# A change to a kernel

A Trainium2 kernel in raw Bass. Each change is traced through the code before it is run; then its result is given, and at the end why.

## The inputs

From the reference program:

~~~python
D_MODEL = 1024
BATCH = 1
SEQ = 512
DEPTH = 2
PLE_DIM = 256
FOX_HEADS = 8
FOX_HEAD_DIM = 64
FOX_WIDTH = FOX_HEADS * FOX_HEAD_DIM
HG_HEADS = 4
HG_KEY_DIM = 128
HG_VAL_DIM = 128
HG_WIDTH = HG_HEADS * HG_VAL_DIM
MIX_WIDTH = FOX_WIDTH + HG_WIDTH
IN_COLS = 3 * FOX_WIDTH + FOX_HEADS + 4 * HG_WIDTH
QUERY_BLOCK = 128
HG_CHUNK = 32
PEER_HEADS = 8
PEER_N_KEYS = 128
PEER_N_EXPERTS = PEER_N_KEYS * PEER_N_KEYS
PEER_QUERY_DIM = 256
PEER_HALF_DIM = PEER_QUERY_DIM // 2
PEER_TOPK = 16
PEER_TOKEN_BLOCK = 128
DEEPNORM_ALPHA = (2 * DEPTH) ** 0.25
DEEPNORM_BETA = (8 * DEPTH) ** -0.25
LN_EPS = 1e-5
RMS_EPS = 1e-6
MASK_VALUE = -1e30
LB_FLOOR = 1e-30
kernel_name = 'hybrid_fox_hgrn2_peer_deepnorm'
_drawn_inputs = setup_inputs
def setup_inputs(seed: int = 0) -> dict:
    key = jax.random.key(seed)
    ks = jax.random.split(key, 24)
    def nrm(k, shape, std):
        return std * jax.random.normal(k, shape, jnp.float32)
    beta = DEEPNORM_BETA
    col_scale = jnp.concatenate([
        jnp.ones((2 * FOX_WIDTH,), jnp.float32),
        jnp.full((FOX_WIDTH,), beta, jnp.float32),
        jnp.ones((FOX_HEADS + 2 * HG_WIDTH,), jnp.float32),
        jnp.full((HG_WIDTH,), beta, jnp.float32),
        jnp.ones((HG_WIDTH,), jnp.float32)])
    return {
        'x': nrm(ks[0], (BATCH, SEQ, D_MODEL), 1.0),
        'p': nrm(ks[1], (DEPTH, BATCH, SEQ, PLE_DIM), 1.0),
        'emb_ln_g': 1.0 + nrm(ks[2], (D_MODEL,), 0.02),
        'emb_ln_b': nrm(ks[3], (D_MODEL,), 0.02),
        'w_in': nrm(ks[4], (DEPTH, D_MODEL, IN_COLS), D_MODEL ** -0.5) * col_scale,
        'fox_fb': 1.0 + nrm(ks[5], (DEPTH, FOX_HEADS), 0.5),
        'fox_norm_g': 1.0 + nrm(ks[6], (DEPTH, FOX_WIDTH), 0.02),
        'hg_lb_logits': nrm(ks[7], (DEPTH, HG_HEADS * HG_KEY_DIM), 0.5),
        'hg_norm_g': 1.0 + nrm(ks[8], (DEPTH, HG_WIDTH), 0.02),
        'w_out': nrm(ks[9], (DEPTH, MIX_WIDTH, D_MODEL), beta * MIX_WIDTH ** -0.5),
        'ln1_g': 1.0 + nrm(ks[10], (DEPTH, D_MODEL), 0.02),
        'ln1_b': nrm(ks[11], (DEPTH, D_MODEL), 0.02),
        'peer_wq': nrm(ks[12], (DEPTH, D_MODEL, PEER_HEADS * PEER_QUERY_DIM), D_MODEL ** -0.5),
        'peer_keys': nrm(ks[13], (DEPTH, PEER_HEADS, 2, PEER_N_KEYS, PEER_HALF_DIM), PEER_HALF_DIM ** -0.5),
        'peer_u': nrm(ks[14], (DEPTH, PEER_N_EXPERTS, D_MODEL), D_MODEL ** -0.5),
        'peer_v': nrm(ks[15], (DEPTH, PEER_N_EXPERTS, D_MODEL), beta * PEER_HEADS ** -0.5),
        'ple_gate_w': nrm(ks[16], (DEPTH, D_MODEL, D_MODEL), D_MODEL ** -0.5),
        'ple_w': nrm(ks[17], (DEPTH, PLE_DIM, D_MODEL), beta * PLE_DIM ** -0.5),
        'ln2_g': 1.0 + nrm(ks[18], (DEPTH, D_MODEL), 0.02),
        'ln2_b': nrm(ks[19], (DEPTH, D_MODEL), 0.02),
    }
def setup_inputs(seed=0):
    import zlib
    import numpy as np
    out = dict(_drawn_inputs(seed))
    spreads = {}
    factors = {'fox_norm_g': 5.213, 'hg_norm_g': 7.826}
    for name, (base, spread) in spreads.items():
        noise = np.random.default_rng([zlib.crc32(name.encode()), seed]).standard_normal(out[name].shape)
        drawn = base * np.exp(spread * noise) if base else spread * noise
        out[name] = __import__('jax').numpy.asarray(drawn.astype(out[name].dtype))
    for name, factor in factors.items():
        out[name] = (out[name] * factor).astype(out[name].dtype)
    return out
~~~

## The kernel

This version passes the check below. Parts that the changes do not touch are left out, as marked.

~~~python
from contextlib import ExitStack
import concourse.bass as bass
from concourse import mybir
P = 128
T = 512
D = 1024
NT = T // P
NC = D // P
FH, FD = 8, 64
FW = FH * FD
HH, HD = 4, 128
HW = HH * HD
IN_COLS = 3 * FW + FH + 4 * HW
# ... lines 14 to 18 left out
PANEL = 512
KC = NC // 2
RING = 4
# ... lines 22 to 25 left out
DT = T - P
# ... lines 27 to 30 left out
TURNS = {FIRST_CHUNK - 4: 1, FIRST_CHUNK + 28: 2, FIRST_CHUNK + 60: 3}
EARLY_DOTS = 18
LATE_DOTS = 6
ADDED = [0] * (LATE_DOTS + 1)
for tile_ in range(LATE_DOTS + 1, NK):
    ADDED.append(ADDED[-1] + 1 + (tile_ % 4 == 0 and ADDED[-1] < tile_ - 3))
UBUF, VBUF = 5, 8
URING, VRING = 3, 4
ABANKS, GBANKS, IOTA_BANK = (4, 5, 0), (1, 2), 3
WSLOTS = 4
# ... lines 41 to 46 stand in the diff
LN_SPLIT = 2.0 ** 60
ALU = mybir.AluOpType
ACT = mybir.ActivationFunctionType
F32 = mybir.dt.float32
BF16 = mybir.dt.bfloat16
F32R = mybir.dt.float32r
U32 = mybir.dt.uint32
AX_X = mybir.AxisListType.X
class Signal:
    def __init__(self, sem, per_layer, before=0):
        self.sem, self.per_layer, self.before, self.made = sem, per_layer, before, 0
def build(nc, x, pT, emb_g, emb_b, w_in, fox_fb, fox_g, lbl, hg_g, w_out, ln1_g, ln1_b,
# ... lines 59 to 61 left out
    SCALE = FD ** -0.5
    act_dram = nc.dram_tensor("act_scratch", (DEPTH, UPANELS, P, GROUP * DT), F32).ap()
    gate_dram = nc.dram_tensor("gate_scratch", (DEPTH, BLOCKS, P, NK, TB), F32).ap()
    c0 = 3 * FW + FH
# ... lines 66 to 76 left out
    with ExitStack() as ctx:
        def sb(name, shape, dt=F32):
            return ctx.enter_context(nc.sbuf_tensor(name, shape, dt))
        names = []
        def sig(name, per_layer, before=0):
            s = Signal(ctx.enter_context(nc.semaphore(name)), per_layer, before)
            names.append((name, s))
            return s
        ps = ctx.enter_context(nc.psum_tensor("ps", [P, BANKS, 512], F32))
        h = sb("h", [P, NT, D])
        with ExitStack() as shared:
            hT_hi, hT_lo = (shared.enter_context(nc.sbuf_tensor(n, [P, NC, T], F32R)) for n in ("hT_hi", "hT_lo"))
        rows_mem = sb("rows_mem", [P, VBUF, D])
        panel = sb("panel", [P, 2, KC * PANEL])
        lng = sb("lng", [P, 2, D])
        ng = sb("ng", [P, 2, 512])
        pTs = sb("pTs", [P, 2, T])
        cst = sb("cst", [P, consts.shape[1]])
        cb = sb("cb", [P, 2 * P], BF16)
# ... lines 96 to 100 left out
        with ExitStack() as shared:
            half("below_w", 8192)
            w_hi, w_lo = (half(n, GROUP * DT)[:].rearrange("p (g t) -> p g t", g=GROUP) for n in ("w_hi", "w_lo"))
            half("below_v", 1024)
            v_hi, v_lo = (half(n, VRING * D)[:].rearrange("p (g d) -> p g d", g=VRING) for n in ("v_hi", "v_lo"))
        with ExitStack() as shared:
            half("below_ring2", 12288)
            ring2_hi, ring2_lo = half("ring2_hi", RING * PANEL), half("ring2_lo", RING * PANEL)
        with ExitStack() as shared:
            half("between", 21504)
# ... lines 111 to 119 stand in the diff
        rstd = sb("rstd", [P, NT])
        ident = cst[:, 0:128]
        cmask = cst[:, 128:256]
        iota = cst[:, 256:384]
        level_mask = cst[:, 384:384 + MASKED * P].rearrange("p (l n) -> p l n", n=P)
        reset = cst[:, 384 + MASKED * P:384 + MASKED * P + T]
        zeros = reset[:, 0:1].to_broadcast([P, PANEL])
        ident_b, cmask_b = cb[:, 0:128], cb[:, 128:256]
        def part(at, *shape):
            n = 1
            for s in shape:
                n *= s
            ap = arena[:, at:at + n]
# ... lines 133 to 137 left out
        fqT = part(0, 4, T)
        fkT = part(2048, 4, T)
        fv = part(4096, NT, FW)
        gt = [part(2048 * j, HH, T) for j in range(3)]
        hqT = part(7168, HH, T)
        kT = part(9216, HH, T)
        b = part(11264, HH, T)
        hi = part(13312, NT, HW)
        silu = part(15360, NT, HW)
        qe = part(17408, HH, T)
        kd = part(19456, HH, T)
        mix = part(21504, NT, D)
        pqT = part(0, 2 * PH, T)
# ... lines 151 to 156 left out
        kdT = sb("kdT", [P, 2, P])
# ... lines 158 to 176 left out
        def zed_pieces(hd):
            if hd % 2:
                return [rows_mem[:, 0:2, :].rearrange("p a (l t) -> p (a l) t", t=T),
                        rows_mem[:, 2:4, :].rearrange("p a (l t) -> p (a l) t", t=T)[:, 0:3]]
            return [lng[:].rearrange("p a (l t) -> p (a l) t", t=T),
                    pTs[:], part(6144, 1, T)]
# ... lines 183 to 192 left out
        AT = rows_mem[:, 4, 0:4 * P].rearrange("p (a g n) -> p a g n", a=2, n=P)
        ffw = work[0:FH, 0:3 * T].rearrange("p (a t) -> p a t", a=3)
        negc = ffw[:, 1, :]
        nmax = sb("nmax", [P, 2])
        psum_p = sb("psum_p", [P, 4])
        rinv = sb("rinv", [P, 2])
        smax = sb("smax", [P, 2])
        state = sb("state", [P, HH, HD])
# ... lines 201 to 208 left out
        eblast = sb("eblast", [P, HH * NT])
        ssq = sb("ssq", [P, 16])
        fox_ssq = sb("fox_ssq", [P, NT])
        lb_in = sb("lb_in", [P, DEPTH, HH])
        lb_all = sb("lb_all", [P, DEPTH, HH])
        lb_t = sb("lb_t", [P, 2, HH])
        lb = sb("lb", [P, 2, HH])
        sel_s = sb("sel_s", [P, PH, TOPK])
        sel_u = sb("sel_u", [P, PH, TOPK], U32)
        sel_p = sb("sel_p", [P, PH, TOPK])
        expert = sb("expert", [P, SLOTS])
        table = sb("table", [P, 3, SLOTS])
        gate = table[:, 2, :].rearrange("p (h k) -> p h k", k=TOPK)
        gate_e = sb("gate_e", [P, PH, TOPK])
        gsum = sb("gsum", [P, 2, PH])
# ... lines 224 to 228 left out
        gains_in = sig("gains_in", 32)
        ln1_in = sig("ln1_in", 32)
        ln2_in = sig("ln2_in", 32)
        pT_in = sig("pT_in", 16)
        keys_in = sig("keys_in", 16)
        panel_in = [sig(f"panel_in{s}", 16 * LOADS // 2) for s in range(2)]
        h_ready = sig("h_ready", 2 * NT, NT)
        lb_shift = sig("lb_shift", 0, 1)
        lb_exp = sig("lb_exp", 0, 1)
# ... lines 238 to 244 stand in the diff
        hT_lo_ready = sig("hT_lo_ready", 3 * NC)
        ring_hi_ready = sig("ring_hi_ready", SPLITS)
        ring_lo_ready = sig("ring_lo_ready", SPLITS)
        ring_used = sig("ring_used", SPLITS, RING)
        products = sig("products", 3 * (len(MIXER_PANELS) + len(GATE_PANELS)))
        ff_z = sig("ff_z", 1)
        ff_e = sig("ff_e", 1)
        negc_ready = sig("negc_ready", 1)
        hf_ready = sig("hf_ready", HH)
# ... lines 254 to 264 left out
        NS = FH * NT
        scored = sig("scored", NS)
        nmax_ready = sig("nmax_ready", NS)
        probs_ready = sig("probs_ready", NS)
# ... lines 269 to 272 left out
        NH = HH * NT
# ... lines 274 to 277 left out
        squares = sig("squares", 1 + NH)
        a_done = sig("a_done", NH)
        at_ready = sig("at_ready", MASKED * NH)
# ... lines 281 to 343 left out
            def mark(self, ins, s, n=1):
                ins.then_inc(s.sem, n)
                s.made += n
                return s.made - self.layer * s.per_layer
# ... lines 348 to 358 left out
        table_bank = ps[:, GBANKS[1], :]
        def need_v_lo(pr, j):
            pr.need(v_lo_odd if j % 2 else v_lo_even, j // 2 + 1)
        G_T1 = 0
        G_PROJ = G_T1 + NC
        G_T2 = 0
        G_OUT = G_T2 + NC
        G_T3 = G_OUT + 8
        G_Q = G_T3 + NC
# ... lines 368 to 373 stand in the diff
        def level_bank(half):
            return ps[:, 1 + half, :]
        decay_bank, hg_o_bank = ps[:, 3, :], ps[:, 4, :]
        @block.sync
        def _(sp):
            sp.dma_start(h[:], x.rearrange("(i p) d -> p i d", p=P)).then_inc(x_in.sem, 16)
            sp.dma_start(lb_in[:], lbl).then_inc(lb_loaded.sem, 16)
            for k, a in enumerate((emb_g, emb_b)):
                sp.dma_start(lng[:, k, :], a.partition_broadcast(P)).then_inc(emb_in.sem, 16)
            sp.dma_start(cst[:], consts).then_inc(const_in.sem, 16)
            for layer in range(0, DEPTH):
                pr = Program(sp, layer)
                at = bass.ds(layer, 1)
                def load_panel(k):
                    dst = panel[:, k % 2]
                    if k == 0:
                        src = w_in[at, :, 3 * FW:3 * FW + P].rearrange("l (c p) n -> p (l c) n", p=P)
                        dst = dst[:, 0:NC * P].rearrange("p (c n) -> p c n", n=P)
                    elif k == K_PLE:
                        src = ple_w[at].rearrange("l (c p) n -> p (l c) n", p=P)
                        dst = dst.rearrange("p (c n) -> p c n", n=D)
                    else:
                        j, rows = ((k - 1) // 2, (k - 1) % 2) if k < K_U else ((k - K_GATE) // 2, (k - K_GATE) % 2)
                        w, col = (MIXER_PANELS if k < K_U else GATE_PANELS)[j]
                        src = w[at, rows * KC * P:(rows + 1) * KC * P, col:col + PANEL].rearrange(
# ... lines 399 to 401 left out
                def row(a):
                    return a[at].rearrange("l d -> (l d)").partition_broadcast(P)
# ... lines 404 to 408 left out
                pr.mark(sp.dma_start(ff_bias[:], fox_fb[at].rearrange("l h -> h l")), ff_in, 16)
                load_panel(1)
                for k, a in enumerate((fox_g, hg_g)):
                    pr.mark(sp.dma_start(ng[:, k, :], row(a)), gains_in, 16)
                for k in range(2, K_PLE + 1):
                    if k == 17:
                        sp.wait_ge(a_done.sem, layer * a_done.per_layer + NH)
                        for n, a in enumerate((ln1_g, ln1_b)):
                            pr.mark(sp.dma_start(lng[:, n, :], row(a)), ln1_in, 16)
                        pr.mark(sp.dma_start(pTs[:], pT[at].rearrange("l (c p) t -> p (l c) t", p=P)), pT_in, 16)
                    if k == K_U - 6:
                        sp.wait_ge(h_ready.sem, layer * h_ready.per_layer + h_ready.before + NT)
                        pr.mark(sp.dma_start(keys_s, keysT[at].rearrange("l d a n -> d (l a) n")), keys_in, 16)
# ... lines 422 to 431 left out
                for j in range(NK):
                    if j == 6 * TILE_SLOTS:
                        sp.wait_ge(dotted.sem, layer * dotted.per_layer + SLOTS)
                        for k, a in enumerate((ln2_g, ln2_b)):
# ... lines 436 to 443 left out
        def _(pe):
            pe.wait_ge(const_in.sem, 16)
            pe.wait_ge(casts.sem, casts.before)
            for layer in range(0, DEPTH):
# ... lines 448 to 455 left out
                def turn(src, g0, n, tiles_before=None):
                    o = [take(g0 + c, (hT_lo_ready, n * NC + c + 1)) for c in range(NC)]
                    for i in range(NT):
                        if tiles_before is not None:
                            pe.wait_ge(h_ready.sem, layer * h_ready.per_layer + h_ready.before + tiles_before + i + 1)
                        for c in range(NC):
                            mm = nc.tensor.transpose(o[c][:, i * P:(i + 1) * P], src[:, i, c * P:(c + 1) * P], ident)
# ... lines 463 to 466 left out
                def next_chunk():
                    pe.wait_ge(ring_lo_ready.sem, layer * ring_lo_ready.per_layer + used[0] + 1)
                    at = (used[0] % RING) * PANEL
                    ring = (ring_hi, ring_lo) if used[0] < S_WQ else (ring2_hi, ring2_lo)
                    return [w[:, at:at + PANEL] for w in ring]
                def matmul3(o, lhs, rhs, start, stop):
                    for n, (a, b_) in enumerate(((1, 0), (0, 1), (0, 0))):
# ... lines 474 to 493 left out
                for part_ in range(2):
                    w = next_chunk()
                    for c in range(4):
                        mm = matmul3(o, [x_[:, c * P:(c + 1) * P] for x_ in w],
                                     [x_[:, 4 * part_ + c, :] for x_ in (hT_hi, hT_lo)],
                                     part_ + c == 0, part_ == 1 and c == 3)
                    used[0] += 1
                    pr.mark(mm, ring_used)
                for k in range(7):
                    o4 = []
                    for m in range(4):
                        g += 1
# ... lines 506 to 534 stand in the diff
                    for j in range(i + 1):
                        mm = nc.tensor.matmul(fox_o_bank[:, 0:FD], probsT[:, s % 2, j * P:(j + 1) * P],
                                              fv[:, j, hd * FD:(hd + 1) * FD], start=(j == 0), stop=(j == i))
                    pr.mark(mm, pv_done)
                def level_products(j):
                    hd, i = j // NT, j % NT
                    toks = slice(i * P, (i + 1) * P)
                    pe.wait_ge(z_ready.sem, layer * z_ready.per_layer + hd + 1)
                    if j >= 1:
                        pe.wait_ge(at_ready.sem, layer * at_ready.per_layer + MASKED * j)
# ... lines 545 to 556 left out
                def decay_turn(j):
# ... lines 558 to 561 left out
                    pr.mark(nc.tensor.transpose(decay_bank[:, 0:P], kd[:, hd, i * P:(i + 1) * P], ident), kd_turned)
# ... lines 563 to 574 left out
                        mm = nc.tensor.matmul(hg_o_bank[:, 0:HD], AT[:, j % 2, g, :], vv,
                                              start=(g == 0 and i == 0), stop=(g == 1))
                    pr.mark(mm, o_done)
                def state_update(j):
                    hd, i = j // NT, j % NT
                    up = hd * (NT - 1) + i
                    pe.wait_ge(kdT_ready.sem, layer * kdT_ready.per_layer + up + 1)
                    pr.mark(nc.tensor.matmul(decay_bank[:, 0:HD], kdT[:, up % 2, :], hi[:, i, hd * HD:(hd + 1) * HD],
                                             start=True, stop=True), u_done)
                pe.wait_ge(negc_ready.sem, layer * negc_ready.per_layer + 1)
# ... lines 585 to 612 stand in the diff
                for half in range(2):
                    project([take(G_OUT + 4 * half + i, (pre1, 4 * half + i + 1)) for i in range(NT)], True)
                turn(h, G_T3, 2, 0)
                def query_panel(k):
                    project([take(G_Q + Q_AT[k] + m, ((pq_act, pq_dve)[m % 2], 2 * k + m // 2 + 1)) for m in range(4)],
                            False)
                def key_scores(k):
                    pe.wait_ge(pq_act.sem, layer * pq_act.per_layer + 2 * k + 2)
                    pe.wait_ge(pq_dve.sem, layer * pq_dve.per_layer + 2 * k + 2)
                    for i in range(NT):
# ... lines 623 to 658 left out
                for j in range(NK):
# ... lines 660 to 666 left out
                    for c in range(NC):
                        mm = matmul3(a_bank(j)[:, 0:DT], [x_[:, j % URING, c, :] for x_ in (u_hi, u_lo)],
                                     [x_[:, c, P:T] for x_ in (hT_hi, hT_lo)], c == 0, c == NC - 1)
                    pr.mark(mm, a_full)
                    if j in TURNS:
# ... lines 672 to 677 left out
                        for k in range(3):
                            mm = nc.tensor.transpose(table_bank[:, k * P:(k + 1) * P], table[:, k, :], ident)
# ... lines 680 to 705 left out
        def _(act):
# ... lines 707 to 710 left out
            for layer in range(0, DEPTH):
# ... lines 712 to 742 left out
                def level_exps(hd):
                    act.wait_ge(lev_ready.sem, layer * lev_ready.per_layer + hd + 1)
                    for piece in zed_pieces(hd):
                        last = nc.scalar.activation(piece, piece, ACT.Exp)
                    pr.mark(last, lev_exp)
                level_exps(0)
                act.wait_ge(hdec_ready.sem, layer * hdec_ready.per_layer + 1)
                for k, dst in enumerate((fqT, fkT)):
                    for m in range(4):
# ... lines 752 to 758 stand in the diff
                        act.wait_ge(rinv_ready.sem, layer * rinv_ready.per_layer + s - 1)
                    pr.mark(nc.scalar.activation(probs[:, s % 2, 0:n], fox_s_bank(s)[:, 0:n], ACT.Exp,
# ... lines 761 to 773 stand in the diff
                                                 scale=rinv[:, s % 2:s % 2 + 1]), fox_out)
                def decay_copy(j):
                    hd, i = j // NT, j % NT
                    up = hd * (NT - 1) + i
                    act.wait_ge(kd_turned.sem, layer * kd_turned.per_layer + up + 1)
                    if up >= 2:
                        act.wait_ge(u_done.sem, layer * u_done.per_layer + up - 1)
                    pr.mark(nc.scalar.copy(kdT[:, up % 2, :], decay_bank[:, 0:P]), kdT_ready)
                def hg_copy(j):
                    hd, i = j // NT, j % NT
                    act.wait_ge(o_done.sem, layer * o_done.per_layer + j + 1)
                    cols = mix[:, i, FW + hd * HD:FW + (hd + 1) * HD]
                    pr.mark(nc.scalar.copy(cols, hg_o_bank[:, 0:HD]), o_out)
                    act.wait_ge(o_out.sem, layer * o_out.per_layer + j + 1)
# ... lines 788 to 807 stand in the diff
                act.wait_ge(fox_out.sem, layer * fox_out.per_layer + NS)
                for i in range(NT):
                    last = nc.scalar.activation(hT_lo[:, NT + i, :], mix[:, i, 0:FW], ACT.Square,
                                                accum_out=fox_ssq[:, i:i + 1])
                pr.mark(last, squares)
                root(1, fox_ssq[:])
                root(2, ssq[:])
                turn(G_T2, 1)
                root(3, rstd[:])
# ... lines 817 to 953 left out
        def _(pool):
            pool.wait_ge(const_in.sem, 16)
            pool.sem_inc(ring_used.sem, ring_used.before)
            for layer in range(0, DEPTH):
                pr = Program(pool, layer)
                def split(src, n, e):
                    at = slice(e % RING * PANEL, e % RING * PANEL + PANEL)
                    pool.wait_ge(ring_used.sem, layer * SPLITS + n)
                    r_hi, r_lo = (ring_hi, ring_lo) if e < S_WQ else (ring2_hi, ring2_lo)
                    nc.gpsimd.tensor_tensor(r_hi[:, at], src, zeros, ALU.subtract).then_inc(ring_hi_ready.sem, 1)
                    pool.wait_ge(ring_hi_ready.sem, layer * SPLITS + n)
                    nc.gpsimd.tensor_tensor(r_lo[:, at], src, r_hi[:, at].bitcast(F32),
                                            ALU.subtract).then_inc(ring_lo_ready.sem, 1)
                def split_panels(first, end, k0, n0):
                    for j in range(first, end):
# ... lines 969 to 994 left out
                for j in range(NK):
                    pool.wait_ge(u_hi_ready.sem, layer * u_hi_ready.per_layer + j + 1)
                    pr.mark(nc.gpsimd.tensor_tensor(u_lo[:, j % URING].rearrange("p c n -> p (c n)"), u_tile(j),
                                                    u_hi[:, j % URING].rearrange("p c n -> p (c n)").bitcast(F32),
                                                    ALU.subtract), u_lo_ready)
# ... lines 1000 to 1006 left out
                def v_lo_part(j):
                    if j % 2:
                        pool.wait_ge(v_hi_ready.sem, layer * v_hi_ready.per_layer + j + 1)
                        pr.mark(nc.gpsimd.tensor_tensor(v_lo[:, j % VRING], v_tile(j), v_hi[:, j % VRING].bitcast(F32),
                                                        ALU.subtract), v_lo_odd)
# ... lines 1012 to 1027 left out
        def _(dve):
            before = [0]
            def first(ins):
                ins.then_inc(dve_step.sem, 1)
                before[0] += 1
                dve.wait_ge(dve_step.sem, before[0])
            def norm(src, step, root, signal):
# ... lines 1035 to 1043 left out
                for i in range(NT):
                    last = nc.vector.tensor_scalar(h[:, i, :], src[:, i, :], mv[:, i, 0:1], rstd[:, i:i + 1],
                                                   ALU.subtract, ALU.mult)
# ... lines 1047 to 1054 left out
            first(nc.vector.tensor_copy(lb_t[:, 0, :], lb_in[:, 0, :]))
            for k in range(1, DEPTH):
                first(nc.vector.tensor_tensor(lb_t[:, 0, :], lb_t[:, 0, :], lb_in[:, k, :], ALU.max))
            for k in range(DEPTH):
                last = nc.vector.tensor_tensor(lb_in[:, k, :], lb_in[:, k, :], lb_t[:, 0, :], ALU.subtract)
            last.then_inc(lb_shift.sem, 1)
            dve.wait_ge(lb_exp.sem, 1)
            first(nc.vector.tensor_copy(lb_t[:, 0, :], lb_in[:, 0, :]))
            for k in range(1, DEPTH):
                first(nc.vector.tensor_tensor(lb_t[:, 0, :], lb_t[:, 0, :], lb_in[:, k, :], ALU.add))
            first(nc.vector.reciprocal(lb_t[:, 1, :], lb_t[:, 0, :]))
            for k in range(DEPTH):
                last = nc.vector.tensor_tensor(lb_in[:, k, :], lb_in[:, k, :], lb_t[:, 1, :], ALU.mult)
            first(last)
            first(nc.vector.tensor_copy(lb_all[:, 0, :], lb_in[:, 0, :]))
            for k in range(1, DEPTH):
                first(nc.vector.tensor_tensor(lb_all[:, k, :], lb_all[:, k - 1, :], lb_in[:, k, :], ALU.add))
            first(nc.vector.tensor_copy(lb_t[:, 0, :], lb_in[:, 0, :]))
# ... lines 1073 to 1078 stand in the diff
                ins.then_inc(var_ready.sem, 1)
                dve.wait_ge(root_ready.sem, 1)
            norm(h, first, root0, lambda ins: ins.then_inc(h_ready.sem, 1))
# ... lines 1082 to 1088 stand in the diff
                def step(ins):
                    n = pr.mark(ins, dve_step)
                    dve.wait_ge(dve_step.sem, layer * dve_step.per_layer + dve_step.before + n)
                def root(ins):
                    pr.need(root_ready, pr.mark(ins, var_ready))
                def turn(g0, n):
                    for c in range(NC):
                        dve.wait_ge(hT_hi_ready.sem, layer * hT_hi_ready.per_layer + n * NC + c + 1)
                        pr.mark(nc.vector.tensor_tensor(hT_lo[:, c, :], bank(g0 + c), hT_hi[:, c, :].bitcast(F32),
                                                        ALU.subtract), hT_lo_ready)
# ... lines 1099 to 1104 left out
                step(nc.vector.tensor_scalar(ffw[:, 0, :], bank(G_PROJ)[0:FH, :], ff_bias[:], None, ALU.add))
                pr.mark(nc.vector.scalar_tensor_tensor(out=ffw[:, 1, :], in0=ffw[:, 0, :], scalar=-1.0, in1=ffw[:, 0, :],
                                                       op0=ALU.mult, op1=ALU.min), ff_z)
                for m in range(HH):
                    product(pr, m)
                    pr.mark(nc.vector.tensor_scalar(gt[0][:, m, :], bank(G_PROJ + 1 + m), 80.0, None, ALU.min),
                            hf_ready)
                dve.wait_ge(ff_e.sem, layer * ff_e.per_layer + 1)
                step(nc.vector.scalar_tensor_tensor(out=ffw[:, 2, :], in0=ffw[:, 0, :], scalar=0.0, in1=ffw[:, 1, :],
                                                    op0=ALU.min, op1=ALU.subtract))
                step(nc.vector.memset(ffw[:, 1, :], 1.0))
# ... lines 1116 to 1124 stand in the diff
                for m in range(HH):
                    last = nc.vector.tensor_scalar(kT[:, m, :], kT[:, m, :], lb[:, 1, m:m + 1], None, ALU.mult)
                step(last)
                step(nc.vector.tensor_tensor(gt[0], gt[0], kT, ALU.mult))
                for m in range(HH):
                    last = nc.vector.tensor_scalar(gt[0][:, m, :], gt[0][:, m, :], lb[:, 0, m:m + 1], None, ALU.add)
                step(last)
                nc.vector.tensor_scalar(gt[1], gt[0], 1.0 / LN_SPLIT, None, ALU.max)
                pr.mark(nc.vector.tensor_scalar(gt[2], gt[0], LN_SPLIT, 1.0, ALU.mult, ALU.min), f_ready)
                dve.wait_ge(f_log.sem, layer * f_log.per_layer + 1)
# ... lines 1135 to 1150 left out
                def exponents(hd, levels):
                    if hd >= 2:
                        dve.wait_ge(a_done.sem, layer * a_done.per_layer + NT * (hd - 1))
                    for lev in levels:
# ... lines 1155 to 1157 left out
                        mid = bb[:, :, 0, m - 1:m].to_broadcast([P, T // (2 * m), m])
                        nc.vector.tensor_tensor(dd[:, :, 0, :], mid, bb[:, :, 0, :], ALU.subtract)
                        last = nc.vector.tensor_tensor(dd[:, :, 1, :], bb[:, :, 1, :], mid, ALU.subtract)
# ... lines 1161 to 1171 left out
                        pr.mark(last, z_ready)
                LOW, HIGH = range(1, 5), range(5, LEVELS)
                dve.wait_ge(hdec_ready.sem, layer * hdec_ready.per_layer + 1)
                def values(dst, n):
                    for i in range(NT):
                        product(pr, n + i)
                        pr.mark(nc.vector.tensor_copy(dst[:, i, :], bank(G_PROJ + 1 + n + i)), v_ready)
                exponents(0, LOW)
                values(hi, 12)
                exponents(0, HIGH)
# ... lines 1182 to 1188 stand in the diff
                        dve.wait_ge(nmax_ready.sem, layer * nmax_ready.per_layer + s - 1)
                    step(nc.vector.tensor_reduce(smax[:, s % 2:s % 2 + 1], fox_s_bank(s)[:, 0:n], AX_X, ALU.max))
                    pr.mark(nc.vector.tensor_scalar(nmax[:, s % 2:s % 2 + 1], smax[:, s % 2:s % 2 + 1], -SCALE, None,
                                                    ALU.mult), nmax_ready)
                def fox_sum(s):
                    dve.wait_ge(probs_ready.sem, layer * probs_ready.per_layer + s + 1)
                    if s >= 2:
                        dve.wait_ge(fox_out.sem, layer * fox_out.per_layer + s - 1)
                    pr.mark(nc.vector.reciprocal(rinv[:, s % 2:s % 2 + 1], psum_p[:, s % 2:s % 2 + 1]), rinv_ready)
                def fox_norm():
                    dve.wait_ge(squares.sem, layer * squares.per_layer + 1 + NH)
# ... lines 1200 to 1207 left out
                def masked(j):
# ... lines 1209 to 1211 left out
                    for k in range(3):
                        for g in range(2):
                            at, got, where = AT[:, j % 2, g, :], level_bank(g)[:, k * P:(k + 1) * P], level_mask[:, 3 * g + k, :]
                            if k == 0:
                                pr.mark(nc.vector.tensor_tensor(at, got, where, ALU.mult), at_ready)
                            else:
                                dve.wait_ge(at_ready.sem, layer * at_ready.per_layer + MASKED * j + 2 * k + g - 1)
                                pr.mark(nc.vector.copy_predicated(at, where.bitcast(U32), got), at_ready)
                def carry(j):
# ... lines 1221 to 1224 left out
                        ins = nc.vector.tensor_copy(state[:, hd, :], decay_bank[:, 0:HD])
                    else:
                        dve.wait_ge(state_ready.sem, layer * state_ready.per_layer + up)
                        ins = nc.vector.scalar_tensor_tensor(out=state[:, hd, :], in0=state[:, hd, :],
                                                             scalar=eblast[:, j:j + 1], in1=decay_bank[:, 0:HD],
                                                             op0=ALU.mult, op1=ALU.add)
                    pr.mark(ins, state_ready)
                for j in range(NH + 1):
                    if j < NH:
                        fox_max(2 * j)
# ... lines 1235 to 1242 stand in the diff
                        fox_sum(2 * j)
                        if ahead < HH and turn_ >= 2:
                            times_keys_queries(ahead, (LOW, HIGH)[turn_ - 2])
                    if j >= 1 and (j - 1) % NT < NT - 1:
                        carry(j - 1)
                fox_norm()
                dve.wait_ge(o_out.sem, layer * o_out.per_layer + HH * NT)
                dve.wait_ge(mix_ready.sem, layer * mix_ready.per_layer + 1)
                dve.wait_ge(squares.sem, layer * squares.per_layer + 1 + NH)
                o_hg = mix[:, :, FW:2 * FW]
                root(nc.vector.tensor_scalar(ssq[:], ssq[:], 1.0 / HD, RMS_EPS, ALU.mult, ALU.add))
                step(nc.vector.reciprocal(ssq[:], ssq[:]))
                for i in range(NT):
                    for hd in range(HH):
                        cols = slice(FW + hd * HD, FW + (hd + 1) * HD)
# ... lines 1258 to 1278 left out
                def key_tops(i, q, part_):
                    values = scores(i).rearrange("p (a n) -> p a n", n=NK)
                    tt = top[:, i % 2]
                    first8 = part_ < 3
                    at_ = slice(0, 8) if first8 else slice(8, 16)
                    if part_ == 0:
                        dve.wait_ge(score_sb.sem, layer * score_sb.per_layer + NT * q + i + 1)
                    for a in range(4 * q, 4 * q + 4):
                        if part_ in (0, 3):
                            last = nc.vector.max(tt[:, a, at_], values[:, a, :])
                        elif part_ in (1, 4):
# ... lines 1290 to 1293 left out
                    if part_ == 4:
                        step(nc.vector.tensor_copy(top_i[i % 2][:, 4 * q:4 * q + 4, :], top_u))
                def routing(i, k):
                    ti = top_i[i % 2].rearrange("p (h a) k -> p h a k", a=2)
                    ts = top[:, i % 2].rearrange("p (h a) k -> p h a k", a=2)
                    if k == 5:
                        step(nc.vector.tensor_scalar(ti[:, :, 0, :], ti[:, :, 0, :], float(NK), None, ALU.mult))
                        off = 0
                        for a in range(8):
                            nb = STAIR[a]
                            for src, dst in ((ts, cand_s), (ti, cand_i)):
                                nc.vector.tensor_tensor(dst[:, :, off:off + nb], src[:, :, 1, 0:nb],
                                                        src[:, :, 0, a:a + 1].to_broadcast([P, PH, nb]), ALU.add)
                            off += nb
                        for src, dst in ((ts, cand_s), (ti, cand_i)):
                            last = nc.vector.tensor_tensor(dst[:, :, off:CAND], src[:, :, 0, 8:TOPK],
                                                           src[:, :, 1, 0:1].to_broadcast([P, PH, 8]), ALU.add)
                        step(last)
                    if k in (6, 7):
                        at_ = slice(8 * (k - 6), 8 * (k - 6) + 8)
# ... lines 1314 to 1323 left out
                    if k == 8:
                        pr.need(routed, pr.mark(nc.vector.tensor_copy(sel_p[:], sel_u[:]), routed))
                        pr.mark(nc.vector.tensor_tensor(gate_e[:], sel_s[:], sel_s[:, :, 0:1]
                                                        .to_broadcast([P, PH, TOPK]), ALU.subtract), sel_shift)
                    if 9 <= k < 17:
                        a = k - 9
                        places = iota_ps if i > 1 else iota
                        step(nc.vector.tensor_tensor(
                            pick, places[:, 0:CAND].rearrange("p (o c) -> p o c", o=1).to_broadcast([P, TOPK, CAND]),
                            sel_p[:, a, :].rearrange("p (k o) -> p k o", o=1).to_broadcast([P, TOPK, CAND]),
                            ALU.is_equal))
                        step(nc.vector.tensor_tensor(
                            pick, pick, cand_i[:, a:a + 1, :].to_broadcast([P, TOPK, CAND]), ALU.mult))
# ... lines 1337 to 1347 left out
                    if k == 18:
# ... lines 1349 to 1352 left out
                        last = nc.vector.tensor_tensor(to, gate_e[:], gsum[:, 1, :].rearrange("p (h o) -> p h o", o=1)
                                                       .to_broadcast([P, PH, TOPK]), ALU.mult)
# ... lines 1355 to 1369 left out
                def one_hots(k):
# ... lines 1371 to 1374 left out
                    for n, hot in enumerate((hot1, hot2)):
                        places = tabT[:, n:n + 1, k * CHUNK:(k + 1) * CHUNK].rearrange("p o c -> p c o")
                        last = nc.vector.tensor_tensor(hot[:, k % 2], iota_ps.rearrange("p (o n) -> p o n", o=1)
                                                       .to_broadcast([P, CHUNK, NK]),
                                                       places.to_broadcast([P, CHUNK, NK]), ALU.is_equal)
# ... lines 1380 to 1389 left out
                for q in range(NT):
                    for i in range(2 if q < 3 else 1):
                        for part_ in range(5):
                            key_tops(i, q, part_)
# ... lines 1394 to 1402 left out
                for part_ in range(5):
                    key_tops(1, 3, part_)
# ... lines 1405 to 1408 left out
                for q in range(NT):
                    for part_ in range(5):
                        key_tops(2, q, part_)
                        if part_ == 4 and 12 + q < EARLY_DOTS:
# ... lines 1413 to 1442 left out
                def low_w(j):
                    dve.wait_ge(w_hi_ready.sem, layer * w_hi_ready.per_layer + j + 1)
                    pr.mark(nc.vector.tensor_tensor(w_lo[:, j % GROUP], wact(j // GROUP)[:, j % GROUP],
                                                    w_hi[:, j % GROUP].bitcast(F32), ALU.subtract), w_lo_ready)
                def low_v(j):
                    if j % 2 == 0:
                        dve.wait_ge(v_hi_ready.sem, layer * v_hi_ready.per_layer + j + 1)
                        pr.mark(nc.vector.tensor_tensor(v_lo[:, j % VRING], v_tile(j), v_hi[:, j % VRING].bitcast(F32),
                                                        ALU.subtract), v_lo_even)
# ... lines 1452 to 1508 left out
def constants():
    import numpy as np
    r = np.arange(P)
    ident = np.eye(P)
# ... lines 1513 to 1523 left out
    starts = np.tile((np.arange(T) % P != 0), (P, 1))
    return np.ascontiguousarray(np.concatenate([ident, causal, iota] + levels + [starts], axis=1).astype(np.float32))
def kernel(**inputs):
# ... lines 1527 to 1553 left out
    args["out"] = nc.dram_tensor("out_h", (T, D), F32, kind="ExternalOutput").ap()
    build(nc, **args)
    r = run(nc, [feed], core_ids=[0])
    return r.results[0]["out_h"].reshape(1, T, D)
~~~

## The check

Each version is built for the chip and then run in the instruction-level simulator with its race detector on. The run must end, and the outputs must be finite and agree with the reference within bounds. A version can fail by a data race, a semaphore race, a deadlock, NaN or inf, wrong values, a read of memory that it has not written, or a refusal by the build. The simulator fills memory that was never written with NaN and refuses most reads of bytes that still belong to an earlier tile.

## Change 1, to the kernel above

~~~diff
--- before.py
+++ after.py
@@ -41,6 +41,7 @@
 TILE_SLOTS = 4
 LEVELS = 8
 MASKED = 6
+LOW_ROW = 32
 STAIR = [TOPK // (a + 1) for a in range(TOPK)]
 CAND = sum(STAIR)
 LN_EPS, RMS_EPS, LB_FLOOR, MASK = 1e-5, 1e-6, 1e-30, -1e30
@@ -111,9 +112,9 @@
             ring_hi, ring_lo = half("ring_hi", RING * PANEL), half("ring_lo", RING * PANEL)
         arena = sb("arena", [P, 25600])
         work = sb("work", [P, 2048])
-        negc_hi = sb("negc_hi", [FH, T], F32R)
-        negc_lo = sb("negc_lo", [FH, T], F32R)
-        head_row = sb("head_row", [FH, FH], F32R)
+        negc_parts = sb("negc_parts", [FD + LOW_ROW + FH, T], F32R)
+        negc_hi, negc_lo = ([negc_parts[r:r + FH, :] for r in (at, FD + at)] for at in (0, LOW_ROW))
+        head_row = sb("head_row", [FD + LOW_ROW + FH, FH], F32R)
         ff_bias = sb("ff_bias", [FH, 1])
         stat = sb("stat", [P, NT, 12])
         mv = sb("mv", [P, NT, 2])
@@ -238,7 +239,7 @@
         var_ready = sig("var_ready", 4, 1)
         root_ready = sig("root_ready", 4, 1)
         casts = sig("casts", 0, 3)
-        dve_step = sig("dve_step", 302, 16)
+        dve_step = sig("dve_step", 302, 18)
         act_step = sig("act_step", 1)
         turned = sig("turned", 3 * NC)
         hT_hi_ready = sig("hT_hi_ready", 3 * NC)
@@ -368,6 +369,8 @@
         Q_AT, S_AT = (0, 4, 12, 20), (8, 16, 24, 28)
         def bank(g):
             return ps[:, g % BANKS, :]
+        def head_tile(s):
+            return 2 * (s // (2 * NT)) + s % 2, s // 2 % NT
         def fox_s_bank(s):
             return ps[:, (0, 5)[s % 2], :]
         fox_t_bank, fox_o_bank = ps[:, 6, :], ps[:, 7, :]
@@ -506,29 +509,34 @@
                         o4.append(take(g, [(hf_ready, m + 1), (qk_ready, m + 1), (silu_ready, m + 1), (v_ready, m + 1),
                                            (qk_ready, 5 + m), (qk_ready, 9 + m), (v_ready, 5 + m)][k]))
                     project(o4, k in (2, 3, 6))
-                def fox_scores(s):
-                    hd, i = s // NT, s % NT
+                def fox_scores(j):
+                    i = j % NT
                     n = (i + 1) * P
-                    o = fox_s_bank(s)
-                    if s >= 2:
-                        pe.wait_ge(probs_ready.sem, layer * probs_ready.per_layer + s - 1)
-                    rows_ = slice(FD * (hd % 2), FD * (hd % 2) + FD)
-                    nc.tensor.matmul(o[:, 0:n], fqT[rows_, hd // 2, i * P:(i + 1) * P], fkT[rows_, hd // 2, 0:n],
-                                     start=True, stop=False)
-                    for part_ in (negc_lo, negc_hi):
-                        nc.tensor.matmul(o[:, 0:n], head_row[:, hd:hd + 1].to_broadcast([FH, P]), part_[:, 0:n],
-                                         start=False, stop=False)
-                    pr.mark(nc.tensor.matmul(o[:, n - P:n], ident_b, cmask_b, start=False, stop=True), scored)
+                    if j >= 1:
+                        pe.wait_ge(probs_ready.sem, layer * probs_ready.per_layer + 2 * j)
+                    pieces = [(0, n)] if n <= 2 * P else [(0, 2 * P), (2 * P, n)]
+                    for k, (c0_, c1_) in enumerate(pieces):
+                        for s in (2 * j, 2 * j + 1):
+                            hd = head_tile(s)[0]
+                            rows_ = slice(FD * (hd % 2), FD * (hd % 2) + FD)
+                            nc.tensor.matmul(fox_s_bank(s)[:, c0_:c1_], fqT[rows_, hd // 2, i * P:(i + 1) * P],
+                                             fkT[rows_, hd // 2, c0_:c1_], start=(k == 0), stop=False)
+                    for s in (2 * j, 2 * j + 1):
+                        o, hd = fox_s_bank(s), head_tile(s)[0]
+                        rows_ = slice(FD * (hd % 2), FD * (hd % 2) + LOW_ROW + FH)
+                        nc.tensor.matmul(o[:, 0:n], head_row[rows_, hd:hd + 1].to_broadcast([LOW_ROW + FH, P]),
+                                         negc_parts[rows_, 0:n], start=False, stop=False)
+                        pr.mark(nc.tensor.matmul(o[:, n - P:n], ident_b, cmask_b, start=False, stop=True), scored)
                 def fox_turn(s):
                     pe.wait_ge(probs_ready.sem, layer * probs_ready.per_layer + s + 1)
                     if s >= 1:
                         pe.wait_ge(probsT_ready.sem, layer * probsT_ready.per_layer + s)
-                    for j in range(s % NT + 1):
+                    for j in range(head_tile(s)[1] + 1):
                         mm = nc.tensor.transpose(fox_t_bank[:, j * P:(j + 1) * P], probs[:, s % 2, j * P:(j + 1) * P],
                                                  ident)
                     pr.mark(mm, probs_turned)
                 def fox_values(s):
-                    hd, i = s // NT, s % NT
+                    hd, i = head_tile(s)
                     pe.wait_ge(probsT_ready.sem, layer * probsT_ready.per_layer + s + 1)
                     if s >= 1:
                         pe.wait_ge(fox_out.sem, layer * fox_out.per_layer + s)
@@ -585,28 +593,25 @@
                 pe.wait_ge(qk_ready.sem, layer * qk_ready.per_layer + 12)
                 pe.wait_ge(silu_ready.sem, layer * silu_ready.per_layer + NT)
                 for j in range(NH + 1):
+                    carried = j >= 1 and (j - 1) % NT < NT - 1
                     if j < NH:
-                        fox_scores(2 * j)
+                        fox_scores(j)
+                    if j >= 1:
+                        fox_turn(2 * j - 2)
+                    if j < NH:
                         if j == 0:
                             pe.wait_ge(v_ready.sem, layer * v_ready.per_layer + 8)
                         level_products(j)
-                    carried = j >= 1 and (j - 1) % NT < NT - 1
                     if j >= 1:
+                        fox_values(2 * j - 2)
                         fox_turn(2 * j - 1)
                     if carried:
                         decay_turn(j - 1)
                     if j >= 1:
-                        fox_values(2 * j - 2)
-                    if j < NH:
-                        fox_scores(2 * j + 1)
-                    if j >= 1:
                         hg_outputs(j - 1)
-                    if j < NH:
-                        fox_turn(2 * j)
+                        fox_values(2 * j - 1)
                     if carried:
                         state_update(j - 1)
-                    if j >= 1:
-                        fox_values(2 * j - 1)
                 pe.wait_ge(mix_ready.sem, layer * mix_ready.per_layer + 2)
                 freed.clear()
                 turn(mix, G_T2, 1)
@@ -752,7 +757,7 @@
                         product(pr, 16 + 4 * k + m)
                         pr.mark(nc.scalar.copy(dst[:, m, :], bank(G_PROJ + 17 + 4 * k + m)), qk_ready)
                 def fox_exps(s):
-                    n = (s % NT + 1) * P
+                    n = (head_tile(s)[1] + 1) * P
                     act.wait_ge(nmax_ready.sem, layer * nmax_ready.per_layer + s + 1)
                     if s >= 2:
                         act.wait_ge(probs_turned.sem, layer * probs_turned.per_layer + s - 1)
@@ -761,13 +766,13 @@
                                                  scale=SCALE, bias=nmax[:, s % 2:s % 2 + 1],
                                                  accum_out=psum_p[:, s % 2:s % 2 + 1]), probs_ready)
                 def fox_copy(s):
-                    n = (s % NT + 1) * P
+                    n = (head_tile(s)[1] + 1) * P
                     act.wait_ge(probs_turned.sem, layer * probs_turned.per_layer + s + 1)
                     if s >= 2:
                         act.wait_ge(pv_done.sem, layer * pv_done.per_layer + s - 1)
                     pr.mark(nc.scalar.copy(probsT[:, s % 2, 0:n], fox_t_bank[:, 0:n]), probsT_ready)
                 def fox_scaled(s):
-                    hd, i = s // NT, s % NT
+                    hd, i = head_tile(s)
                     act.wait_ge(rinv_ready.sem, layer * rinv_ready.per_layer + s + 1)
                     act.wait_ge(pv_done.sem, layer * pv_done.per_layer + s + 1)
                     pr.mark(nc.scalar.activation(mix[:, i, hd * FD:(hd + 1) * FD], fox_o_bank[:, 0:FD], ACT.Copy,
@@ -788,20 +793,19 @@
                     pr.mark(nc.scalar.activation(hT_lo[:, NT + hd // 2, 0:P], cols, ACT.Square,
                                                  accum_out=ssq[:, i * HH + hd:i * HH + hd + 1]), squares)
                 for j in range(NH + 1):
+                    if j >= 1:
+                        fox_copy(2 * j - 2)
                     if j < NH:
                         fox_exps(2 * j)
                     if j >= 1:
+                        fox_scaled(2 * j - 2)
                         fox_copy(2 * j - 1)
-                        if (j - 1) % NT < NT - 1:
-                            decay_copy(j - 1)
-                        fox_scaled(2 * j - 2)
                     if j < NH:
                         fox_exps(2 * j + 1)
                     if j >= 1:
+                        if (j - 1) % NT < NT - 1:
+                            decay_copy(j - 1)
                         hg_copy(j - 1)
-                    if j < NH:
-                        fox_copy(2 * j)
-                    if j >= 1:
                         fox_scaled(2 * j - 1)
                     if j % NT == 1 and j // NT + 1 < HH:
                         level_exps(j // NT + 1)
@@ -1073,6 +1077,8 @@
             for k in range(DEPTH):
                 last = nc.vector.tensor_tensor(lb_all[:, k, :], lb_all[:, k, :], lb_t[:, 0, :], ALU.subtract)
             first(last)
+            first(nc.vector.memset(negc_parts[:].bitcast(F32), 0.0))
+            first(nc.vector.memset(head_row[:].bitcast(F32), 0.0))
             dve.wait_ge(x_in.sem, 16)
             dve.wait_ge(emb_in.sem, 32)
             def root0(ins):
@@ -1082,7 +1088,9 @@
             assert before[0] == dve_step.before, before[0]
             dve.wait_ge(const_in.sem, 16)
             nc.vector.tensor_copy(ident_b, ident).then_inc(casts.sem, 1)
-            nc.vector.tensor_copy(head_row[:], ident[0:FH, 0:FH]).then_inc(casts.sem, 1)
+            for r in (LOW_ROW, FD, FD + LOW_ROW):
+                nc.vector.tensor_copy(head_row[r:r + FH, :], ident[0:FH, 0:FH])
+            nc.vector.tensor_copy(head_row[0:FH, :], ident[0:FH, 0:FH]).then_inc(casts.sem, 1)
             nc.vector.tensor_copy(cmask_b, cmask).then_inc(casts.sem, 1)
             for layer in range(0, DEPTH):
                 pr = Program(dve, layer)
@@ -1116,9 +1124,11 @@
                 step(nc.vector.tensor_tensor_scan(out=ffw[:, 0, :], data0=ffw[:, 1, :], data1=ffw[:, 2, :],
                                                   initial=0.0, op0=ALU.mult, op1=ALU.add))
                 step(nc.vector.tensor_scalar(negc, ffw[:, 0, :], -1.0 / SCALE, None, ALU.mult))
-                step(nc.vector.tensor_copy(negc_hi[:], negc))
-                pr.mark(nc.vector.tensor_tensor(negc_lo[:], negc, negc_hi[:].bitcast(F32), ALU.subtract),
-                        negc_ready)
+                nc.vector.tensor_copy(negc_hi[1], negc)
+                step(nc.vector.tensor_copy(negc_hi[0], negc))
+                for low in negc_lo:
+                    last = nc.vector.tensor_tensor(low, negc, negc_hi[0].bitcast(F32), ALU.subtract)
+                pr.mark(last, negc_ready)
                 dve.wait_ge(hf_exp.sem, layer * hf_exp.per_layer + HH)
                 step(nc.vector.tensor_scalar(kT, gt[0], 1.0, None, ALU.add))
                 step(nc.vector.reciprocal(kT, kT))
@@ -1182,7 +1192,7 @@
                 times_keys_queries(0, range(1, LEVELS))
                 values(fv, 24)
                 def fox_max(s):
-                    n = (s % NT + 1) * P
+                    n = (head_tile(s)[1] + 1) * P
                     dve.wait_ge(scored.sem, layer * scored.per_layer + s + 1)
                     if s >= 2:
                         dve.wait_ge(probs_ready.sem, layer * probs_ready.per_layer + s - 1)
@@ -1235,8 +1245,8 @@
                     if j >= 1:
                         fox_sum(2 * j - 1)
                     if j < NH:
+                        fox_max(2 * j + 1)
                         masked(j)
-                        fox_max(2 * j + 1)
                         ahead, turn_ = j // NT + 1, j % NT
                         if ahead < HH and turn_ < 2:
                             exponents(ahead, (LOW, HIGH)[turn_])
~~~

### Trace

1. Hunks in order.
- `LOW_ROW = 32`: new constant.
- `negc_parts` [104, T] F32R replaces two [8, T] tiles; `negc_hi` and `negc_lo` become lists of row slices; `head_row` grows to [104, 8].
- `dve_step` before: 16 to 18.
- `head_tile(s)` maps s to (head, tile).
- `fox_scores(j)` scores two heads into banks 0 and 5, in column pieces, with one 40-row product for both parts of negc. `fox_turn` and `fox_values` use `head_tile`.
- The PE loop is reordered.
- ACT: `fox_exps`, `fox_copy` and `fox_scaled` use `head_tile`; the loop is reordered.
- DVE: two memsets, four copies into `head_row`, negc written at four places, `fox_max(2j+1)` ahead of `masked(j)`.

2. Slices. The generator gives `negc_hi` rows 0:8 and 64:72, and `negc_lo` rows 32:40 and 96:104. The tensor has 64+32+8 = 104 partitions, so the last slice ends exactly at the edge. Per-partition space falls from 2048+2048 bytes to 2048, with `head_row` still 32 bytes. No space sum is needed.

3. Does every row that PE reads have a writer? `rows_` is 0:40 for an even head and 64:104 for an odd one. Rows 8:32 and 72:96 come only from `memset(negc_parts[:].bitcast(F32), 0.0)` and its `head_row` twin. Each sits in `first`, which waits for completion before later copies. `head_row` then gets the identity at 32, 64, 96 and 0. The `casts` increment rides on the copy to row 0, issued last on strict-FIFO VectorE, and PE waits for `casts.before` = 3. The increments are still three. No NaN rows remain.

4. Operand rules for these writes. The copies have one input at partition 0 and outputs at 32, 64 or 96, eight partitions each. The subtraction has two SBUF inputs, `negc` (`ffw`, partitions 0 to 7) and `negc_hi[0]` (partition 0). They share a quadrant, so the different-quadrant hang in the Trainium skill's page "VectorE: DVE Perf Modes" does not arise. The memsets write F32 views of tensors that TensorE reads as F32R. Zero is exact in either format, but whether the build wants an F32R producer for those bytes the Trainium skill does not say. That stays as residual doubt.

5. Ordering of negc. `nc.vector.tensor_copy(negc_hi[1], negc)` is followed by `step(... negc_hi[0] ...)`, which waits; the subtractions then read `negc_hi[0]`. The last one raises `negc_ready`, after both copies and the other subtraction on the same queue. PE waits for `negc_ready` before the loop. The count of `step` calls here is still one, so 302 holds. The prologue gains two `first` calls, so 16 becomes 18 and the assert holds. In layer 1 these rows are rewritten after DVE has seen every `scored` of layer 0, hence after the PE reads.

6. The 40-row product. For head 3, column 3 of `head_row` over rows 64:104 is 1 at row 67 (64+3) and row 99 (96+3). The moving rows there are hi[3] and lo[3], and every other product is zero. The result is hi+lo broadcast over 128 outputs, the same bias as the former two products. For head 0 the rows are 0 and 32. Both start partitions, 0 and 64, match the row groups, and K = 40 fits the 64 rows there.

7. `head_tile`: s=0 gives (0,0), s=1 (1,0), s=7 (1,3), s=8 (2,0), s=31 gives 2·3+1=7 and 15%4=3. `fox_scores(j)` uses i=j%4, equal to s//2%4 for both s. All 32 head/tile pairs occur once. Softmax lengths in `fox_max`, `fox_exps`, `fox_copy` and `fox_turn` all come from the same i.

8. Flags in the score bank. At i=0 or 1 there is one piece. At i=2, n=384: pieces 0:256 with start and 256:384 without. At i=3: 0:256 and 256:512. Could the second piece add stale data? The page "PSUM — Partial Sum Buffer" says a starting matmul clears the bits of its whole bank in the quadrants written, here all four. The second piece therefore finds clear bits and overwrites. The bias over 0:n then adds onto set bits, as does the mask. The other head's start acts on bank 5, not bank 0.

9. Row tiles in one bank. Even-head work on rows 0 to 63 goes to bank 0, odd on rows 64 to 127 to bank 5. The bias product stays in the same row half as the head's scores, and the full-height mask product overlaps each half. Different row tiles running together therefore write different banks.

10. Bank ownership at j=0. Both banks are now written before level products. Bank 0 last held g=32 and bank 5 g=29, freed by the query/key copies; `qk_ready` 12 is waited before the loop. Banks 1 and 2 are still guarded by `v_ready` 8 before `level_products(0)`.

11. Bank reuse. `fox_scores(j)` waits for `probs_ready` 2j: the exps of 2j-2 and 2j-1, each of which waited for its `nmax_ready`, so both DVE and ACT reads are over. Bank 6: `fox_turn(s)` waits for `probsT_ready` s. Bank 7: `fox_values(s)` waits for `fox_out` s. Slots of `probs`, `probsT`, `rinv`, `psum_p` and `nmax` keep their own s-1 waits, and s stays ascending on each engine.

12. Deadlock, first trips. j=0: PE scores 0 and 1, then levels(0). DVE max(0), max(1), masked(0), exponents, sum(0). ACT exps(0), exps(1). j=1: PE has `probs_ready` 2, scores 2 and 3, turn(0), levels(1) on `at_ready` 6 from masked(0). ACT copy(0), exps(2) on `nmax_ready` 3, scaled(0) on `rinv_ready` 1 and `pv_done` 1; PE values(0) needs only `probsT_ready` 1. PE turn(1) needs `probsT_ready` 1; ACT copy(1) follows. exps(3) needs max(3), which DVE reaches after sum(1). decay_turn(0), decay_copy(0), hg_outputs(0), hg_copy(0), values(1) on `probsT_ready` 2 and `fox_out` 1, then scaled(1). state_update(0) on `kdT_ready` 1, then carry(0). It closes.

13. Middle trip j=6. sum(11) needs `fox_out` 10, meaning scaled(9), in ACT trip 5. sum(12) needs `fox_out` 11, scaled(10), which ACT does after exps(12); that needs PE values(10), behind levels(6) and masked(5), both available. exps(13) needs `rinv_ready` 12, sum(11), ahead of max(13) on DVE. No backward edge.

14. Hand-off of heads. Exponents(2) at j=4 wait for `a_done` 4, level products 0 to 3. levels(4) needs `z_ready` 2, made by the end of DVE trip 3. `level_exps` still follows HIGH exponents at j%4==1.

15. Last trip j=16. PE: turn(30), values(30), turn(31), hg_outputs(15), values(31); 15%4=3, so no decay. ACT: copy(30), scaled(30), copy(31), hg_copy(15), scaled(31). DVE sum(31), with sum(30) done in trip 15. Totals reach 32, matching NS.

16. State path. hg_outputs(j-1) still precedes state_update(j-1), so the carry cannot overwrite `state` early. decay_copy still precedes state_update through `kdT_ready`. The waits inside `decay_turn`, `hg_outputs` and `masked` are left out, but their order relative to each other is kept: levels(j), decay_turn(j-1), hg_outputs(j-1), state_update(j-1) as before. Moving max(2j+1) ahead of masked(j) needs only `fox_scores(j)`, issued before levels(j).

17. Weighing. No race, cycle, value error or unwritten read was found. The riskiest new access is the 40-row read over gap rows, closed by the two memsets in `first` and the `casts` wait. The second riskiest is the unstarted second piece, closed by the bank-wide clear. What remains is a builder objection to F32 zeros feeding F32R operands. The forecast is a pass.

Verdict before the run: it passes the check (chance of passing: 79 in 100).

### Result

The version passed the check.

## Why change 1 passed

A near version failed with a data race:

~~~text
PsumBankConflict: PSUM bank conflict (core 0): PE WRITE(ps) and the earlier PE WRITE(ps) both use PSUM bank 5, partitions 0-31, and nothing orders them: the earlier instruction is PE instruction #730 and engine PE is only synchronized with PE instructions through #680. PSUM collision: two Tensor Engine matmuls from different row tiles (stationary operands at SBUF partitions 64 and 0, tiling mode 64x128) write the same PSUM bank quadrant (partitions 0-127 and 0-127) without ordering. The PE array runs different row tiles of one tiling mode concurrently; on trn2 this is NRT error 1004 (PSUM_COLLISION) at 4 or more fp32 columns per matmul and silently wrong sums at 1-2 columns.
[cut]
~~~

From that version to this one:

~~~diff
--- before.py
+++ after.py
@@ -113,7 +113,7 @@
         arena = sb("arena", [P, 25600])
         work = sb("work", [P, 2048])
-        negc_parts = sb("negc_parts", [LOW_ROW + FH, T], F32R)
-        negc_hi, negc_lo = negc_parts[0:FH, :], negc_parts[LOW_ROW:LOW_ROW + FH, :]
-        head_row = sb("head_row", [LOW_ROW + FH, FH], F32R)
+        negc_parts = sb("negc_parts", [FD + LOW_ROW + FH, T], F32R)
+        negc_hi, negc_lo = ([negc_parts[r:r + FH, :] for r in (at, FD + at)] for at in (0, LOW_ROW))
+        head_row = sb("head_row", [FD + LOW_ROW + FH, FH], F32R)
         ff_bias = sb("ff_bias", [FH, 1])
         stat = sb("stat", [P, NT, 12])
@@ -524,6 +524,7 @@
                     for s in (2 * j, 2 * j + 1):
                         o, hd = fox_s_bank(s), head_tile(s)[0]
-                        nc.tensor.matmul(o[:, 0:n], head_row[:, hd:hd + 1].to_broadcast([LOW_ROW + FH, P]),
-                                         negc_parts[:, 0:n], start=False, stop=False)
+                        rows_ = slice(FD * (hd % 2), FD * (hd % 2) + LOW_ROW + FH)
+                        nc.tensor.matmul(o[:, 0:n], head_row[rows_, hd:hd + 1].to_broadcast([LOW_ROW + FH, P]),
+                                         negc_parts[rows_, 0:n], start=False, stop=False)
                         pr.mark(nc.tensor.matmul(o[:, n - P:n], ident_b, cmask_b, start=False, stop=True), scored)
                 def fox_turn(s):
@@ -1088,5 +1089,6 @@
             dve.wait_ge(const_in.sem, 16)
             nc.vector.tensor_copy(ident_b, ident).then_inc(casts.sem, 1)
-            nc.vector.tensor_copy(head_row[LOW_ROW:LOW_ROW + FH, :], ident[0:FH, 0:FH])
+            for r in (LOW_ROW, FD, FD + LOW_ROW):
+                nc.vector.tensor_copy(head_row[r:r + FH, :], ident[0:FH, 0:FH])
             nc.vector.tensor_copy(head_row[0:FH, :], ident[0:FH, 0:FH]).then_inc(casts.sem, 1)
             nc.vector.tensor_copy(cmask_b, cmask).then_inc(casts.sem, 1)
@@ -1123,7 +1125,9 @@
                                                   initial=0.0, op0=ALU.mult, op1=ALU.add))
                 step(nc.vector.tensor_scalar(negc, ffw[:, 0, :], -1.0 / SCALE, None, ALU.mult))
-                step(nc.vector.tensor_copy(negc_hi, negc))
-                pr.mark(nc.vector.tensor_tensor(negc_lo, negc, negc_hi.bitcast(F32), ALU.subtract),
-                        negc_ready)
+                nc.vector.tensor_copy(negc_hi[1], negc)
+                step(nc.vector.tensor_copy(negc_hi[0], negc))
+                for low in negc_lo:
+                    last = nc.vector.tensor_tensor(low, negc, negc_hi[0].bitcast(F32), ALU.subtract)
+                pr.mark(last, negc_ready)
                 dve.wait_ge(hf_exp.sem, layer * hf_exp.per_layer + HH)
                 step(nc.vector.tensor_scalar(kT, gt[0], 1.0, None, ALU.add))
~~~

The place where it could most easily have broken is bank 5. For an odd head the score product has its stationary operand on rows 64:128, because `rows_` starts at `FD * (hd % 2)`, and the bias product accumulates into the same bank. This version slices both bias operands with a `rows_` of the same start, so that product uses rows 64:104, in the same 64-row tile. Hunks 1, 3 and 4 supply what those rows need: 104 partitions, the identity at rows 64 and 96, and both parts of negc there. `head_tile` gives even heads bank 0 and odd heads bank 5, so the interleaved score products of the two heads never share a bank.

The near version used the whole `head_row` and `negc_parts`, rows 0:40, for every head. Its message reports row tiles at partitions 64 and 0, mode 64x128, both writing bank 5. It does not name source lines, but the odd head's score product (rows 64:128) and that bias product (rows 0:40) fit both partitions and the bank, and the version that moves only the bias product's rows, with the data they need, passes.

The rule, in the message and on the skill's PSUM page, is that different row tiles of one tiling mode must not write one bank quadrant unordered. The starting kernel also put odd-head scores at 64 and bias at 0, but with K = 8; likely the 32-row mode differed from the scores' 64-row mode and protected it.

On a chip. No chip run of this version is shown, and a pass in the simulator leaves that open.

The trace in hindsight. The forecast was right. Step 9 decides it: the bias "stays in the same row half" (step 6) and each half has its own bank. Step 9 cites no rule, though, and step 17 ranks the gap rows and the unstarted second piece as the riskiest accesses, while the near version broke on the row tile. The recounted rows 67 and 99, banks for g=32 and g=29, and waits at j=6 all agree. The run settles step 4's doubt for the build and simulator: these two memsets of F32 zeros under F32R operands are accepted. Step 16 rests partly on left-out waits in `decay_turn`, `hg_outputs` and `masked`; step 10 takes BANKS as 8 from a left-out line.

To carry over. When products that accumulate into one PSUM bank are merged or given a new contraction height, compare the start partition and row-tile size of each stationary operand: two different row tiles of one tiling mode must not write that bank quadrant without ordering.
